# A change to a kernel

A Trainium2 kernel in Tile for eight cores. Each change is traced through the code before it is run; then its result is given, and at the end why.

## The inputs

From the reference program:

~~~python
D_MODEL = 2048
BATCH = 1
SEQ = 256
DEPTH = 1
F32 = jnp.float32
CHUNK = 64
N_META = 16
N_MIXERS = 3
CONV_WIDTH = 31
MLA_HEADS = D_MODEL // 128
MLA_Q_LORA = D_MODEL // 4
MLA_KV_LORA = D_MODEL // 8
MLA_NOPE = 128
MLA_ROPE = 64
MLA_V = 128
ROPE_THETA = 10000.0
Q_BLOCK = 128
HGRN_HEAD_DIM = 128
HGRN_HEADS = D_MODEL // HGRN_HEAD_DIM
HGRN_BLOCK = 16
N_EXPERTS = 32
N_GROUPS = 4
EXPERTS_PER_GROUP = N_EXPERTS // N_GROUPS
TOP_K = 2
EXPERT_FF = D_MODEL // 4
MOE_BLOCK = 256
DEEPNORM_ALPHA = (2 * DEPTH) ** 0.25
DEEPNORM_BETA = (8 * DEPTH) ** -0.25
N_CONV_LAYERS = len(range(0, DEPTH, N_MIXERS))
N_MLA_LAYERS = len(range(1, DEPTH, N_MIXERS))
N_HGRN_LAYERS = len(range(2, DEPTH, N_MIXERS))
LN_EPS = 1e-5
RMS_EPS = 1e-6
kernel_name = 'hybrid_chunk_causal_conv_mla_hgrn2_moe'
~~~

The reference program's inputs, by name, type and shape, before any split over the cores:

~~~text
x: bfloat16 [1, 256, 2048]
meta_tokens: bfloat16 [16, 2048]
ln_mix_g: bfloat16 [1, 2048]
ln_mix_b: bfloat16 [1, 2048]
ln_ffn_g: bfloat16 [1, 2048]
ln_ffn_b: bfloat16 [1, 2048]
conv_pw1_w: bfloat16 [1, 2048, 4096]
conv_pw1_b: bfloat16 [1, 4096]
conv_dw_w: bfloat16 [1, 31, 2048]
conv_dw_b: bfloat16 [1, 2048]
conv_ln_g: bfloat16 [1, 2048]
conv_ln_b: bfloat16 [1, 2048]
conv_pw2_w: bfloat16 [1, 2048, 2048]
conv_pw2_b: bfloat16 [1, 2048]
mla_wdq: bfloat16 [0, 2048, 512]
mla_q_norm_g: bfloat16 [0, 512]
mla_wuq: bfloat16 [0, 512, 3072]
mla_wdkv: bfloat16 [0, 2048, 320]
mla_kv_norm_g: bfloat16 [0, 256]
mla_wukv: bfloat16 [0, 256, 4096]
mla_wo: bfloat16 [0, 2048, 2048]
hgrn_w_in: bfloat16 [0, 2048, 8192]
hgrn_lb_logits: bfloat16 [1, 2048]
hgrn_norm_g: bfloat16 [0, 128]
hgrn_wo: bfloat16 [0, 2048, 2048]
router_w: bfloat16 [2048, 32]
router_b: bfloat16 [32]
moe_w_gate: bfloat16 [1, 32, 2048, 512]
moe_w_up: bfloat16 [1, 32, 2048, 512]
moe_w_down: bfloat16 [1, 32, 512, 2048]
~~~

## The kernel

This version passes the check below. Lines that stand in the diff are not repeated here, as marked.

~~~python
import contextlib
from concourse import bass, mybir
BF = mybir.dt.bfloat16
F32 = mybir.dt.float32
AF = mybir.ActivationFunctionType
ALU = mybir.AluOpType
AX = mybir.AxisListType
CORES = ("core_a", "core_b", "hbm")
D = 2048
T = 256
L = 272
NM = 16
KT = 16
W = 31
FF = 512
C = 64
ALPHA = 2.0 ** 0.25
# ... lines 18 to 24 stand in the diff
    def tile(self, shape, dtype, name):
        n = 4 if dtype == F32 else 2
        for x in shape[1:]:
            n *= x
        t = self.pool.tile(shape, dtype, name=name, offset=self.at)
        self.at += -(-n // 32) * 32
        return t
def input_shard_spec():
    return {
        "conv_dw_w": (None, None, CORES),
        "conv_dw_b": (None, CORES),
        "conv_ln_g": (None, CORES),
        "conv_ln_b": (None, CORES),
        "conv_pw2_w": (None, None, CORES),
        "conv_pw2_b": (None, CORES),
        "moe_w_gate": (None, CORES, None, None),
        "moe_w_up": (None, CORES, None, None),
        "moe_w_down": (None, CORES, None, None),
    }
def kernel(tc, ins, outs):
    nc = tc.nc
    V, S, G, PE, SP = nc.vector, nc.scalar, nc.gpsimd, nc.tensor, nc.sync
    out = outs[0]
    with (
        tc.sbuf_pool(name="keep", bufs=1) as keep,
        tc.sbuf_pool(name="wa", bufs=NA) as wa,
        tc.sbuf_pool(name="moe", bufs=2) as moe,
        tc.psum_pool(name="ps", bufs=8) as psum,
        contextlib.ExitStack() as outer,
# ... lines 54 to 62 stand in the diff
        identb = keep.tile([128, 128], BF, name="identb")
# ... lines 64 to 74 stand in the diff
        bsel = keep.tile([4, 128], BF, name="bsel")
        vec4 = keep.tile([4, 4, 512], BF, name="vec4")
        lnv = keep.tile([128, 4, 512], BF, name="lnv")
        gcon = keep.tile([128, 32], F32, name="gcon")
        bcon = keep.tile([128, 32], F32, name="bcon")
# ... lines 80 to 86 stand in the diff
        xt = keep.tile([128, KT, 4 * C], BF, name="xt")
        G.memset(identf[:], 0.0)
        G.affine_select(out=identf[:], in_=identf[:], compare_op=ALU.not_equal, fill=1.0, base=0,
# ... lines 90 to 101 stand in the diff
                cc.wait_inc(cc.sems[i], inc, acquire=[acq if acq is not None else dst])
            chunk_no = [0]
            def chunk(src):
                i = chunk_no[0] % (NA + NB)
                chunk_no[0] += 1
                wt = (wa if i < NA else wb).tile([128, 512], BF, tag="w", name=f"w{chunk_no[0]}")
                SP.dma_start(out=wt[:], in_=src)
                return wt
            if True:
                cl = outer.enter_context(tc.sbuf_pool(name="cl", bufs=1))
                conv, late = Bump(cl), Bump(cl)
                early_cm = tc.sbuf_pool(name="early", bufs=1)
                early = early_cm.__enter__()
                xin = early.tile([128, 2, D], BF, name="xin")
                meta = early.tile([NM, D], BF, name="meta")
                w1 = early.tile([128, KT, 2, 256], BF, name="w1")
                w2 = conv.tile([128, KT, 256], BF, name="w2")
                sm = early.tile([104, 128], BF, name="sm")
                rw = conv.tile([128, KT, 32], BF, name="rw")
                gb2 = conv.tile([128, 2, KT], BF, name="gb2")
# ... lines 122 to 131 stand in the diff
                            out=w1[:, kk * 4:(kk + 1) * 4, ag, :],
# ... lines 133 to 151 stand in the diff
                        in_=ins["x"][0, :, bass.ds(pid * 256, 256)].rearrange("(s t p) f -> t s p f", t=2, p=16)[t])
                SP.dma_start(out=b2[:], in_=ins["conv_pw2_b"][0, :].partition_broadcast(128))
                SP.dma_start(out=rw[:], in_=ins["router_w"][:, :].rearrange("(p k) e -> p k e", k=KT))
                SP.dma_start(out=rwo[:], in_=ins["router_w"][bass.ds(pid * 256, 256), :].rearrange("(c p) e -> p c e", p=128))
                SP.dma_start(out=gb2[:, 0], in_=ins["ln_mix_g"][0, :].rearrange("(p k) -> p k", k=KT))
                SP.dma_start(out=gb2[:, 1], in_=ins["ln_mix_b"][0, :].rearrange("(p k) -> p k", k=KT))
                SP.dma_start(out=rbias[:], in_=ins["router_b"][:].partition_broadcast(128))
                for i, n in enumerate(["ln_mix_g", "ln_mix_b", "ln_ffn_g", "ln_ffn_b"]):
                    SP.dma_start(out=vec4[:, i, :], in_=ins[n][0, :].rearrange("(b f) -> b f", f=512))
                G.memset(upper[:], 0.0)
# ... lines 162 to 174 stand in the diff
                    tp = ps(f"tp{g0}", (128, 3, L), BF)
# ... lines 176 to 203 stand in the diff
                    V.scalar_tensor_tensor(out=u[:, c, 14:14 + L], in0=p1[0][c][:], scalar=cst[:, 62 + c:63 + c],
# ... lines 205 to 236 stand in the diff
                    for t in range(2):
                        PE.matmul(pbb[:, q, t * 128:(t + 1) * 128], lhsT=cs[:, q, t:t + 1].to_broadcast([128, 128]),
                                  rhs=identf[:], start=(q == 0 and t == 0), stop=True, skip_group_check=True)
# ... lines 240 to 245 stand in the diff
                for c in range(2):
                    gsc, bsc = cst[:, 68 + c:69 + c], cst[:, 70 + c:71 + c]
                    S.activation(sg2[:, c], dlt[:, c], AF.Sigmoid, bias=bsc, scale=gsc)
                    V.tensor_scalar(out=dlt[:, c], in0=dlt[:, c], scalar1=gsc, scalar2=bsc, op0=ALU.mult, op1=ALU.add)
                    V.tensor_tensor(out=act[:, c].rearrange("q (t s p) -> q s t p", t=2, p=16),
# ... lines 251 to 256 stand in the diff
                gmix = cst[:, 72:88]
                gown = conv.tile([128, 2], F32, name="gown")
                V.tensor_copy(gown[:], cst[:, bass.ds(pidv * 2 + 72, 2)])
                for c in range(2):
                    V.tensor_scalar(out=grw[:, c], in0=rwo[:, c], scalar1=gown[:, c:c + 1], scalar2=None, op0=ALU.mult)
                pg = ps("pgcon", (128, 2, 32))
                for i in range(2):
                    for k in range(KT):
                        PE.matmul(pg[:, i], lhsT=gb2[:, i, k:k + 1].to_broadcast([128, 128]), rhs=rw[:, k, :],
# ... lines 266 to 271 stand in the diff
                V.tensor_reduce(out=red16[:], in_=identf[:].rearrange("m (r p) -> m p r", p=16), axis=AX.X, op=ALU.add)
                for t in range(2):
                    V.tensor_copy(red[:, t, t * 16:(t + 1) * 16], red16[:])
                    V.tensor_copy(own[:, t, t * 16:(t + 1) * 16], identb[:, bass.ds(pidv * 16, 16)])
                q32 = conv.tile([128, 32], F32, name="q32")
                V.tensor_reduce(out=q32[:], in_=identf[:].rearrange("m (b j) -> m j b", j=32), axis=AX.X, op=ALU.add)
                V.tensor_copy(quad[:].rearrange("m (b j) -> m b j", j=32), q32[:].unsqueeze(1).to_broadcast([128, 4, 32]))
                for i in range(4):
                    pl = ps(f"plnv{i}")
                    PE.matmul(pl[:], lhsT=bsel[:], rhs=vec4[:, i, :], start=True, stop=True)
# ... lines 282 to 288 stand in the diff
                        lh = every1[:, k // 2, k % 2, t * 128:(t + 1) * 128]
                        PE.matmul(pm[:], lhsT=lh, rhs=w2[:, k, :], start=(k == 0), stop=(k == KT - 1))
# ... lines 291 to 297 stand in the diff
                    hT = conv.tile([128, 2, 128], F32, name=f"hT{t}")
                    S.copy(hT[:], ph[:])
                    pl = ps(f"plog{t}", (128, 32))
# ... lines 301 to 362 stand in the diff
                ml = late.tile([128, 2, 4], BF, name="ml")
                gl = late.tile([128, 2, 4], F32, name="gl")
                V.tensor_copy(ml[:], oh1[:].rearrange("p t g e -> p t (g e)")[:, :, bass.ds(pidv * 4, 4)])
                V.tensor_tensor(out=gl[:], in0=sc[:].rearrange("p t g e -> p t (g e)")[:, :, bass.ds(pidv * 4, 4)],
                                in1=gmx[:].unsqueeze(2).to_broadcast([128, 2, 4]), op=ALU.mult)
                pp = ps("ppos", (128, 2, 4))
                PE.matmul(pp[:], lhsT=upper[:], rhs=ml[:], start=True, stop=False, skip_group_check=True)
                PE.matmul(pp[:, 1], lhsT=onesb[:], rhs=ml[:, 0], start=False, stop=True, skip_group_check=True)
                pos = late.tile([128, 2, 4], F32, name="pos")
                V.tensor_scalar(out=pos[:], in0=ml[:], scalar1=-1000.0, scalar2=1000.0, op0=ALU.mult, op1=ALU.add)
                V.tensor_tensor(out=pos[:], in0=pos[:], in1=pp[:], op=ALU.add)
                selm = late.tile([128, 2, 4, C], BF, name="selm")
                sgm = late.tile([128, 2, 4, C], BF, name="sgm")
# ... lines 376 to 382 stand in the diff
                    if k % 2 == 0:
                        V.tensor_scalar(out=xt[:, k], in0=px[:], scalar1=cst[:, 72 + k:73 + k], scalar2=cst[:, 88 + k:89 + k],
# ... lines 385 to 401 stand in the diff
                                PE.matmul(pe[:, gu, j], lhsT=wt[:, j * 128:(j + 1) * 128], rhs=xt[:, k, e * C:(e + 1) * C],
                                          start=(k == 0 and gu == 0 and j == 0), stop=(k == KT - 1), skip_group_check=True)
                    sgx = moe.tile([128, 4, C], F32, name="sgx")
                    ht = late.tile([128, 4, C], BF, name=f"ht{e}")
                    S.activation(sgx[:], pe[:, 0], AF.Sigmoid)
                    V.tensor_tensor(out=sgx[:], in0=sgx[:], in1=pe[:, 0], op=ALU.mult)
                    V.tensor_tensor(out=ht[:], in0=sgx[:], in1=pe[:, 1], op=ALU.mult)
                    hts.append(ht)
                pz = ps("pz")
                for b in range(4):
                    for t in range(2):
                        PE.matmul(pz[b * 32:(b + 1) * 32, :], lhsT=own[:, t, :], rhs=z[:, t, b * 512:(b + 1) * 512],
                                  start=(t == 0), stop=(t == 1), tile_position=(0, 32 * b))
                V.tensor_tensor(out=base[:], in0=pz[:], in1=lnv[:, 0], op=ALU.mult)
                V.tensor_tensor(out=base[:], in0=base[:], in1=lnv[:, 1], op=ALU.add)
                V.tensor_scalar(out=base[:], in0=base[:], scalar1=ALPHA, scalar2=None, op0=ALU.mult)
                fin = ps("fin")
                for b in range(4):
                    ys = []
                    for pr in range(2):
                        py = ps(f"py{b}{pr}")
                        for k in range(4):
                            for h in range(2):
                                e = 2 * pr + h
                                wt = chunk(ins["moe_w_down"][0, e, k * 128:(k + 1) * 128, b * 512:(b + 1) * 512])
                                PE.matmul(py[h * C:(h + 1) * C, :], lhsT=hts[e][:, k, :], rhs=wt[:], start=(k == 0),
                                          stop=(k == 3), tile_position=(0, h * C), skip_group_check=True)
                        y = moe.tile([128, 512], BF, name=f"y{pr}")
                        if pr == 0:
                            S.copy(y[:], py[:])
                        else:
                            V.tensor_copy(y[:], py[:])
                        ys.append(y)
                    yp = late.tile([128, 2, 512], BF, name=f"yp{b}")
                    for t in range(2):
                        pq = ps(f"pq{b}{t}")
                        for pr in range(2):
                            PE.matmul(pq[:], lhsT=sgt[:, pr, t, :], rhs=ys[pr][:], start=(pr == 0), stop=(pr == 1))
                        if t == 0:
# ... lines 441 to 447 stand in the diff
                f = late.tile([128, 512], F32, name="f")
                fsq = late.tile([128, 512], F32, name="fsq")
                fst = late.tile([128, 2], F32, name="fst")
                V.scalar_tensor_tensor(out=f[:], in0=fin[:], scalar=1.0, in1=base[:], op0=ALU.mult, op1=ALU.add,
                                       accum_out=fst[:, 0:1])
                S.activation(fsq[:], f[:], AF.Square, accum_out=fst[:, 1:2])
                pf = ps("pf", (128, 2))
                PE.matmul(pf[:], lhsT=quad[:], rhs=fst[:], start=True, stop=True)
                fm = late.tile([128, 2], F32, name="fm")
                fr = late.tile([128, 1], F32, name="fr")
                V.tensor_scalar(out=fm[:], in0=pf[:], scalar1=1.0 / D, scalar2=None, op0=ALU.mult)
                V.tensor_tensor(out=fr[:], in0=fm[:, 0:1], in1=fm[:, 0:1], op=ALU.mult)
                V.tensor_tensor(out=fr[:], in0=fm[:, 1:2], in1=fr[:], op=ALU.subtract)
                V.tensor_scalar(out=fr[:], in0=fr[:], scalar1=LN_EPS, scalar2=None, op0=ALU.add)
                G.tensor_tensor(out=fr[:], in0=fr[:], in1=mhalf[:, 0:1], op=ALU.pow)
# ... lines 463 to 469 stand in the diff
                        out=out[0].rearrange("(s j) (b f) -> b j s f", j=32, f=512)[b],
                        in_=every3[b * 32:(b + 1) * 32, :, :],
                    )
~~~

## The check

Each version is built for the chip and then run in the instruction-level simulator with its race detector on. The run must end, and the outputs must be finite and agree with the reference within bounds. A version can fail by a data race, a semaphore race, a deadlock, NaN or inf, wrong values, a read of memory that it has not written, or a refusal by the build. The simulator fills memory that was never written with NaN and refuses most reads of bytes that still belong to an earlier tile. Tile gives a tile its slot at its first write; tiles of one tag take their slots in the order in which the code first writes them, while other ready work may be reordered; a deadlock over slots is found when the kernel is built.

## Change 1, to the kernel above

~~~diff
--- before.py
+++ after.py
@@ -18,7 +18,6 @@
 LN_EPS = 1e-5
 NA = 44
 NB = 52
-MSG = 162
 class Bump:
     def __init__(self, pool):
         self.pool, self.at = pool, 0
@@ -54,9 +53,10 @@
     ):
         def ps(name, shape=(128, 512), dt=F32):
             return psum.tile(list(shape), dt, tag="ps", name=name)
-        every0 = keep.tile([8, 512], F32, name="every0")
+        every0 = keep.tile([128, 8, 4], F32, name="every0")
         every1 = keep.tile([128, 8, 2, T], BF, name="every1")
-        every2 = keep.tile([128, 8, 2, MSG], F32, name="every2")
+        everyh = [keep.tile([128, 8, T], BF, name=f"everyh{t}") for t in range(2)]
+        every2 = keep.tile([128, 8, 2, 34], F32, name="every2")
         rc = [keep.tile([128, 2, 512], BF, name=f"rc{b}") for b in range(4)]
         every3 = keep.tile([128, 8, 512], BF, name="every3")
         cst = keep.tile([128, 104], F32, name="cst")
@@ -64,11 +64,9 @@
         identf = keep.tile([128, 128], F32, name="identf")
         onesb = keep.tile([128, 128], BF, name="onesb")
         mhalf = keep.tile([128, 2], F32, name="mhalf")
-        onesf = keep.tile([8, 128], F32, name="onesf")
         upper = keep.tile([128, 128], BF, name="upper")
         iota_s = keep.tile([128, C], F32, name="iota_s")
-        key8 = keep.tile([128, 8], F32, name="key8")
-        key4 = keep.tile([128, 4], F32, name="key4")
+        iota8 = keep.tile([128, 8], F32, name="iota8")
         red = keep.tile([128, 2, 32], BF, name="red")
         own = keep.tile([128, 2, 32], BF, name="own")
         quad = keep.tile([128, 128], F32, name="quad")
@@ -80,7 +78,8 @@
         rbias = keep.tile([128, 32], BF, name="rbias")
         grw = keep.tile([128, 2, 32], F32, name="grw")
         hres = keep.tile([128, 2, T], F32, name="hres")
-        msg = keep.tile([128, 2, MSG], F32, name="msg")
+        msh = keep.tile([128, 2, T], BF, name="msh")
+        msf = keep.tile([128, 2, 34], F32, name="msf")
         base = keep.tile([128, 512], F32, name="base")
         z = keep.tile([128, 2, D], BF, name="z")
         sgt = keep.tile([128, 2, 2, 128], BF, name="sgt")
@@ -90,12 +89,13 @@
                         pattern=[[-1, 128]], channel_multiplier=1)
         V.tensor_copy(identb[:], identf[:])
         V.memset(onesb[:], 1.0)
-        V.memset(onesf[:], 1.0)
+        wide = keep.tile([128, 512], BF, name="wide")
+        V.memset(wide[:], 0.0)
         G.memset(mhalf[:], -0.5)
         with tc.collective(
             replica_groups=[list(range(8))],
-            shared_outs=[every0[:], every1[:], every2[:], *[r[:] for r in rc], every3[:]],
-            sems=8,
+            shared_outs=[every0[:], every1[:], everyh[0][:], everyh[1][:], every2[:], *[r[:] for r in rc], every3[:]],
+            sems=10,
         ) as cc:
             def send(i, dst, src, acq=None, **kw):
                 inc = cc.remote_dma_broadcast_einops(dst, src, remote_sem=cc.sems[i], **kw)
@@ -122,10 +122,20 @@
                 rwo = conv.tile([128, 2, 32], BF, name="rwo")
                 xres = conv.tile([128, 2, T], BF, name="xres")
                 b2 = conv.tile([128, T], BF, name="b2")
-                SP.dma_start(out=xin[:, 0], in_=ins["x"][0, 0:128, :])
-                SP.dma_start(out=xin[:, 1], in_=ins["x"][0, 128:256, :])
-                SP.dma_start(out=meta[:], in_=ins["meta_tokens"][:, :])
                 pid = SP.partition_id()
+                S.dma_start(out=xin[:, 0], in_=ins["x"][0, 0:128, :])
+                S.dma_start(out=xin[:, 1], in_=ins["x"][0, 128:256, :])
+                S.dma_start(out=meta[:], in_=ins["meta_tokens"][:, :])
+                for c in range(2):
+                    S.dma_start(out=sm[c * 31:(c + 1) * 31, :], in_=ins["conv_dw_w"][0, :, c * 128:(c + 1) * 128])
+                for ag in range(2):
+                    SP.dma_start(out=sm[62 + 2 * ag:64 + 2 * ag, :],
+                                 in_=ins["conv_pw1_b"][0, bass.ds(pid * 256 + ag * D, 256)].rearrange("(c p) -> c p", p=128))
+                S.dma_start(out=sm[66:68, :], in_=ins["conv_dw_b"][0, :].rearrange("(c p) -> c p", p=128))
+                S.dma_start(out=sm[68:70, :], in_=ins["conv_ln_g"][0, :].rearrange("(c p) -> c p", p=128))
+                S.dma_start(out=sm[70:72, :], in_=ins["conv_ln_b"][0, :].rearrange("(c p) -> c p", p=128))
+                S.dma_start(out=sm[72:88, :], in_=ins["ln_mix_g"][0, :].rearrange("(c p) -> c p", p=128))
+                S.dma_start(out=sm[88:104, :], in_=ins["ln_mix_b"][0, :].rearrange("(c p) -> c p", p=128))
                 for kk in range(4):
                     for ag in range(2):
                         SP.dma_start(
@@ -133,19 +143,9 @@
                             in_=ins["conv_pw1_w"][0, kk * 512:(kk + 1) * 512, bass.ds(pid * 256 + ag * D, 256)].rearrange(
                                 "(k p) f -> p k f", p=128),
                         )
-                pida = S.partition_id()
-                for c in range(2):
-                    S.dma_start(out=sm[c * 31:(c + 1) * 31, :], in_=ins["conv_dw_w"][0, :, c * 128:(c + 1) * 128])
-                for ag in range(2):
-                    S.dma_start(out=sm[62 + 2 * ag:64 + 2 * ag, :],
-                                in_=ins["conv_pw1_b"][0, bass.ds(pida * 256 + ag * D, 256)].rearrange("(c p) -> c p", p=128))
-                S.dma_start(out=sm[66:68, :], in_=ins["conv_dw_b"][0, :].rearrange("(c p) -> c p", p=128))
-                S.dma_start(out=sm[68:70, :], in_=ins["conv_ln_g"][0, :].rearrange("(c p) -> c p", p=128))
-                S.dma_start(out=sm[70:72, :], in_=ins["conv_ln_b"][0, :].rearrange("(c p) -> c p", p=128))
-                S.dma_start(out=sm[72:88, :], in_=ins["ln_mix_g"][0, :].rearrange("(c p) -> c p", p=128))
-                S.dma_start(out=sm[88:104, :], in_=ins["ln_mix_b"][0, :].rearrange("(c p) -> c p", p=128))
-                SP.dma_start(out=w2[:, 0:8], in_=ins["conv_pw2_w"][0, 0:1024, :].rearrange("(k p) f -> p k f", p=128))
-                SP.dma_start(out=w2[:, 8:16], in_=ins["conv_pw2_w"][0, 1024:2048, :].rearrange("(k p) f -> p k f", p=128))
+                for kk in range(4):
+                    SP.dma_start(out=w2[:, kk * 4:(kk + 1) * 4],
+                                 in_=ins["conv_pw2_w"][0, kk * 512:(kk + 1) * 512, :].rearrange("(k p) f -> p k f", p=128))
                 for t in range(2):
                     SP.dma_start(
                         out=xres[:, t],
@@ -162,13 +162,17 @@
                 G.affine_select(out=upper[:], in_=upper[:], compare_op=ALU.is_gt, fill=1.0, base=1,
                                 pattern=[[-1, 128]], channel_multiplier=1)
                 G.iota(iota_s[:], pattern=[[1, C]], base=0, channel_multiplier=0, allow_small_or_imprecise_dtypes=True)
-                G.iota(key8[:], pattern=[[-1, 8]], base=8, channel_multiplier=0, allow_small_or_imprecise_dtypes=True)
-                G.iota(key4[:], pattern=[[-1, 4]], base=4, channel_multiplier=0, allow_small_or_imprecise_dtypes=True)
+                G.iota(iota8[:], pattern=[[1, 8]], base=0, channel_multiplier=0, allow_small_or_imprecise_dtypes=True)
                 G.memset(bsel[:], 1.0)
                 G.affine_select(out=bsel[:], in_=bsel[:], compare_op=ALU.is_ge, fill=0.0, base=0,
                                 pattern=[[1, 128]], channel_multiplier=-32)
                 G.affine_select(out=bsel[:], in_=bsel[:], compare_op=ALU.is_ge, fill=0.0, base=31,
                                 pattern=[[-1, 128]], channel_multiplier=32)
+                pwarm = ps("pwarm")
+                sgd = early.tile([128, 1], F32, name="sgd")
+                S.activation(sgd[:], mhalf[:, 0:1], AF.Sigmoid)
+                for i in range(6):
+                    PE.matmul(pwarm[:], lhsT=onesb[:], rhs=wide[:], start=True, stop=True)
                 xT = early.tile([128, KT, L], BF, name="xT")
                 for g0 in range(0, KT, 3):
                     n = min(3, KT - g0)
@@ -176,28 +180,36 @@
                     for i in range(n):
                         k = g0 + i
                         cs = slice(k * 128, (k + 1) * 128)
-                        PE.transpose(tp[:, i, 0:16], meta[:, cs], identb[0:16, 0:16])
                         PE.transpose(tp[:, i, 16:144], xin[:, 0, cs], identb[:])
                         PE.transpose(tp[:, i, 144:272], xin[:, 1, cs], identb[:])
+                        PE.transpose(tp[:, i, 0:16], meta[:, cs], identb[0:16, 0:16])
                     if (g0 // 3) % 2 == 0:
                         V.tensor_copy(xT[:, g0:g0 + n, :], tp[:, 0:n, :])
                     else:
                         S.copy(xT[:, g0:g0 + n, :], tp[:, 0:n, :])
-                tps = ps("tps", (128, 104), BF)
-                PE.transpose(tps[:], sm[:], identb[0:104, 0:104])
-                V.tensor_copy(cst[:], tps[:])
+                    if g0 == 3:
+                        tps = ps("tps", (128, 104), BF)
+                        PE.transpose(tps[:], sm[:], identb[0:104, 0:104])
+                        V.tensor_copy(cst[:], tps[:])
                 dg = early.tile([128, 2 * W, 128], BF, name="dg")
                 for j in range(2 * W):
-                    eng = G if j % 3 == 2 else V
-                    eng.tensor_scalar(out=dg[:, j, :], in0=identb[:], scalar1=cst[:, j:j + 1], scalar2=None, op0=ALU.mult)
+                    dj, sj = dg[:, j, :], cst[:, j:j + 1]
+                    if j % 8 in (2, 6):
+                        G.tensor_scalar(out=dj, in0=identb[:], scalar1=sj, scalar2=None, op0=ALU.mult)
+                    elif j % 8 in (0, 4):
+                        S.activation(dj, identb[:], AF.Copy, scale=sj)
+                    else:
+                        V.tensor_scalar(out=dj, in0=identb[:], scalar1=sj, scalar2=None, op0=ALU.mult)
                 u = early.tile([128, 2, 14 + L], BF, name="u")
                 G.memset(u[:, :, 0:14], 0.0)
                 p1 = [[ps(f"p1_{ag}{c}", (128, L)) for c in range(2)] for ag in range(2)]
-                for k in range(KT):
-                    for ag in range(2):
-                        for c in range(2):
-                            PE.matmul(p1[ag][c][:], lhsT=w1[:, k, ag, c * 128:(c + 1) * 128], rhs=xT[:, k, :],
-                                      start=(k == 0), stop=(k == KT - 1))
+                lag = 5
+                for kk in range(KT + lag):
+                    for c, k in ((0, kk), (1, kk - lag)):
+                        if 0 <= k < KT:
+                            for ag in range(2):
+                                PE.matmul(p1[ag][c][:], lhsT=w1[:, k, ag, c * 128:(c + 1) * 128], rhs=xT[:, k, :],
+                                          start=(k == 0), stop=(k == KT - 1))
                 sg = early.tile([128, 2, L], F32, name="sg")
                 for c in range(2):
                     S.activation(sg[:, c], p1[1][c][:], AF.Sigmoid, bias=cst[:, 64 + c:65 + c])
@@ -205,32 +217,31 @@
                                            in1=sg[:, c], op0=ALU.add, op1=ALU.mult)
                 v = conv.tile([128, 2, T], F32, name="v")
                 vv = conv.tile([128, 2, 2, T], BF, name="vv")
-                pst = ps("pst", (1, 512))
+                pst = ps("pst", (128, 2, 2))
                 for c in range(2):
                     pc = ps(f"pc{c}", (128, T))
                     for j in range(W):
                         PE.matmul(pc[:], lhsT=dg[:, c * W + j, :], rhs=u[:, c, j:j + T], start=(j == 0), stop=(j == W - 1))
+                    S.activation(vv[:, c, 1], pc[:], AF.Square, bias=cst[:, 66 + c:67 + c])
                     V.tensor_scalar(out=v[:, c], in0=pc[:], scalar1=cst[:, 66 + c:67 + c], scalar2=None, op0=ALU.add)
-                    S.activation(vv[:, c, 0], pc[:], AF.Identity, bias=cst[:, 66 + c:67 + c])
-                    S.activation(vv[:, c, 1], pc[:], AF.Square, bias=cst[:, 66 + c:67 + c])
-                for c in range(2):
-                    PE.matmul(pst[:], lhsT=onesb[:, 0:1], rhs=vv[:, c], start=(c == 0), stop=(c == 1))
+                    V.tensor_copy(vv[:, c, 0], v[:, c])
+                    for q in (1, 0):
+                        for t in range(2):
+                            PE.matmul(pst[:, q, t:t + 1], lhsT=vv[:, c, q, t * 128:(t + 1) * 128], rhs=onesb[:, 0:1],
+                                      start=(c == 0 and q == 1 and t == 0), stop=(c == 1), skip_group_check=True)
                 early_cm.__exit__(None, None, None)
                 wb = outer.enter_context(tc.sbuf_pool(name="wb", bufs=NB, reuse_waits="tile"))
-                srow = conv.tile([1, 512], F32, name="srow")
-                V.tensor_copy(srow[:], pst[:])
-                send(0, every0[:], srow[:], repeat="R p f -> S (R p) f")
-                pb = ps("pb", (128, 2, 2))
-                for q in range(2):
-                    for t in range(2):
-                        PE.matmul(pb[:, q, t:t + 1], lhsT=every0[:, q * T + t * 128:q * T + (t + 1) * 128],
-                                  rhs=onesf[:, 0:1], start=(q == 0 and t == 0), stop=True, skip_group_check=True)
+                srow = conv.tile([128, 4], F32, name="srow")
+                V.tensor_copy(srow[:], pst[:].rearrange("p q t -> p (q t)"))
+                send(0, every0[:], srow[:], repeat="R p f -> S p R f")
+                css = conv.tile([128, 4], F32, name="css")
+                V.tensor_reduce(out=css[:], in_=every0[:].rearrange("p r f -> p f r"), axis=AX.X, op=ALU.add)
                 cs = conv.tile([128, 2, 2], F32, name="cs")
                 cv = conv.tile([128, 2], F32, name="cv")
-                V.tensor_scalar(out=cs[:], in0=pb[:], scalar1=1.0 / D, scalar2=None, op0=ALU.mult)
-                V.tensor_tensor(out=cv[:], in0=cs[:, 0], in1=cs[:, 0], op=ALU.mult)
-                V.tensor_tensor(out=cv[:], in0=cs[:, 1], in1=cv[:], op=ALU.subtract)
-                V.tensor_scalar(out=cv[:], in0=cv[:], scalar1=LN_EPS, scalar2=None, op0=ALU.add)
+                V.tensor_scalar(out=cs[:, 0], in0=css[:, 0:2], scalar1=1.0 / D, scalar2=None, op0=ALU.mult)
+                V.tensor_tensor(out=cv[:], in0=css[:, 0:2], in1=css[:, 0:2], op=ALU.mult)
+                V.scalar_tensor_tensor(out=cv[:], in0=css[:, 2:4], scalar=float(D), in1=cv[:], op0=ALU.mult, op1=ALU.subtract)
+                V.tensor_scalar(out=cv[:], in0=cv[:], scalar1=1.0 / D / D, scalar2=LN_EPS, op0=ALU.mult, op1=ALU.add)
                 G.tensor_tensor(out=cs[:, 1], in0=cv[:], in1=mhalf[:], op=ALU.pow)
                 pbb = ps("pbb", (128, 2, T))
                 for q in range(2):
@@ -240,6 +251,7 @@
                 dlt = conv.tile([128, 2, T], F32, name="dlt")
                 for c in range(2):
                     V.tensor_tensor(out=dlt[:, c], in0=v[:, c], in1=pbb[:, 0], op=ALU.subtract)
+                for c in range(2):
                     V.tensor_tensor(out=dlt[:, c], in0=dlt[:, c], in1=pbb[:, 1], op=ALU.mult)
                 act = conv.tile([128, 2, T], BF, name="act")
                 sg2 = conv.tile([128, 2, T], F32, name="sg2")
@@ -251,6 +263,8 @@
                                     in0=dlt[:, c].rearrange("q (s t p) -> q s t p", t=2, p=16),
                                     in1=sg2[:, c].rearrange("q (s t p) -> q s t p", t=2, p=16), op=ALU.mult)
                 send(1, every1[:], act[:], repeat="R p c t -> S p R c t")
+                for i in range(12):
+                    PE.matmul(pwarm[:], lhsT=act[:, 0, 0:128], rhs=wide[:], start=True, stop=True)
                 for t in range(2):
                     V.scalar_tensor_tensor(out=hres[:, t], in0=xres[:, t], scalar=ALPHA, in1=b2[:], op0=ALU.mult, op1=ALU.add)
                 pidv = V.partition_id()
@@ -266,6 +280,8 @@
                                   start=(k == 0), stop=(k == KT - 1))
                 V.tensor_copy(gcon[:], pg[:, 0])
                 V.tensor_copy(bcon[:], pg[:, 1])
+                for c in range(2):
+                    V.scalar_tensor_tensor(out=grw[:, c], in0=gcon[:], scalar=-1.0 / D, in1=grw[:, c], op0=ALU.mult, op1=ALU.add)
                 V.memset(red[:], 0.0)
                 V.memset(own[:], 0.0)
                 red16 = conv.tile([128, 16], F32, name="red16")
@@ -282,7 +298,6 @@
                     S.copy(lnv[:, i], pl[:])
                 hp = conv.tile([128, 2, T], F32, name="hp")
                 hsq = conv.tile([128, 2, T], F32, name="hsq")
-                msf = msg[:, :, 128:162]
                 for t in range(2):
                     pm = ps(f"pm{t}", (128, T))
                     for k in range(KT):
@@ -291,7 +306,8 @@
                     V.scalar_tensor_tensor(out=hp[:, t], in0=pm[:], scalar=1.0, in1=hres[:, t], op0=ALU.mult, op1=ALU.add,
                                            accum_out=msf[:, t, 0:1])
                     S.activation(hsq[:, t], hp[:, t], AF.Square, accum_out=msf[:, t, 1:2])
-                    V.tensor_copy(msg[:, t, 0:128].bitcast(BF), hp[:, t])
+                    V.tensor_copy(msh[:, t], hp[:, t])
+                    send(2 + t, everyh[t][:], msh[:, t], repeat="R p f -> S p R f")
                     ph = ps(f"ph{t}", (128, 2, 128))
                     for c in range(2):
                         PE.transpose(ph[:, c], hp[:, t, c * 128:(c + 1) * 128], identf[:])
@@ -301,62 +317,61 @@
                     for c in range(2):
                         PE.matmul(pl[:], lhsT=hT[:, c], rhs=grw[:, c], start=(c == 0), stop=(c == 1))
                     V.tensor_copy(msf[:, t, 2:34], pl[:])
-                send(2, every2[:], msg[:], repeat="R p t f -> S p R t f")
+                send(4, every2[:], msf[:], repeat="R p t f -> S p R t f")
             if True:
-                st = late.tile([128, 2, 34], F32, name="st")
-                V.tensor_reduce(out=st[:], in_=every2[:, :, :, 128:162].rearrange("p r t f -> p t f r"),
-                                axis=AX.X, op=ALU.add)
-                mean = late.tile([128, 2], F32, name="mean")
+                sst = late.tile([128, 2, 2], F32, name="sst")
+                raw = late.tile([128, 2, 32], F32, name="raw")
+                V.tensor_reduce(out=sst[:], in_=every2[:, :, :, 0:2].rearrange("p r t f -> p t f r"), axis=AX.X, op=ALU.add)
                 rstd = late.tile([128, 2], F32, name="rstd")
                 tm = late.tile([128, 2], F32, name="tm")
-                V.tensor_scalar(out=mean[:], in0=st[:, :, 0], scalar1=1.0 / D, scalar2=None, op0=ALU.mult)
-                V.tensor_tensor(out=tm[:], in0=mean[:], in1=mean[:], op=ALU.mult)
-                V.scalar_tensor_tensor(out=rstd[:], in0=st[:, :, 1], scalar=1.0 / D, in1=tm[:], op0=ALU.mult, op1=ALU.subtract)
-                V.tensor_scalar(out=rstd[:], in0=rstd[:], scalar1=LN_EPS, scalar2=None, op0=ALU.add)
-                G.tensor_tensor(out=rstd[:], in0=rstd[:], in1=mhalf[:], op=ALU.pow)
+                nmr = late.tile([128, 2], F32, name="nmr")
+                V.tensor_tensor(out=tm[:], in0=sst[:, :, 0], in1=sst[:, :, 0], op=ALU.mult)
+                V.scalar_tensor_tensor(out=tm[:], in0=sst[:, :, 1], scalar=float(D), in1=tm[:], op0=ALU.mult, op1=ALU.subtract)
+                V.tensor_scalar(out=tm[:], in0=tm[:], scalar1=1.0 / D / D, scalar2=LN_EPS, op0=ALU.mult, op1=ALU.add)
+                G.tensor_tensor(out=rstd[:], in0=tm[:], in1=mhalf[:], op=ALU.pow)
+                V.tensor_reduce(out=raw[:], in_=every2[:, :, :, 2:34].rearrange("p r t f -> p t f r"), axis=AX.X, op=ALU.add)
                 lg = late.tile([128, 2, 32], F32, name="lg")
                 sc = late.tile([128, 2, 4, 8], F32, name="sc")
                 sel = late.tile([128, 2, 4, 8], F32, name="sel")
-                t1 = late.tile([128, 2, 4, 8], F32, name="t1")
                 oh1 = late.tile([128, 2, 4, 8], F32, name="oh1")
                 oh2 = late.tile([128, 2, 4, 8], F32, name="oh2")
-                mx1 = late.tile([128, 2, 4], F32, name="mx1")
-                mx2 = late.tile([128, 2, 4], F32, name="mx2")
-                kx = late.tile([128, 2, 4], F32, name="kx")
+                m8 = late.tile([128, 2, 4, 8], F32, name="m8")
+                i8 = late.tile([128, 2, 4, 8], mybir.dt.uint32, name="i8")
+                gs = late.tile([128, 2, 8], F32, name="gs")
+                g8 = late.tile([128, 2, 8], F32, name="g8")
+                gi = late.tile([128, 2, 8], mybir.dt.uint32, name="gi")
+                goh = late.tile([128, 2, 4], F32, name="goh")
                 gmx = late.tile([128, 2], F32, name="gmx")
-                for t in range(2):
-                    V.tensor_scalar(out=lg[:, t], in0=gcon[:], scalar1=mean[:, t:t + 1], scalar2=None, op0=ALU.mult)
-                V.tensor_tensor(out=lg[:], in0=st[:, :, 2:34], in1=lg[:], op=ALU.subtract)
-                for t in range(2):
-                    V.scalar_tensor_tensor(out=lg[:, t], in0=lg[:, t], scalar=rstd[:, t:t + 1], in1=bcon[:], op0=ALU.mult,
+                G.memset(gs[:], -1e30)
+                for t in range(2):
+                    V.scalar_tensor_tensor(out=lg[:, t], in0=raw[:, t], scalar=rstd[:, t:t + 1], in1=bcon[:], op0=ALU.mult,
                                            op1=ALU.add)
+                V.scalar_tensor_tensor(out=nmr[:], in0=sst[:, :, 0], scalar=-1.0 / D, in1=rstd[:], op0=ALU.mult, op1=ALU.mult)
                 S.activation(sc[:].rearrange("p t g e -> p t (g e)"), lg[:], AF.Sigmoid)
                 V.tensor_tensor(out=sel[:].rearrange("p t g e -> p t (g e)"), in0=sc[:].rearrange("p t g e -> p t (g e)"),
                                 in1=rbias[:].unsqueeze(1).to_broadcast([128, 2, 32]), op=ALU.add)
                 for t in range(2):
-                    V.tensor_scalar(out=z[:, t].rearrange("p (r f) -> p r f", r=8), in0=every2[:, :, t, 0:128].bitcast(BF),
-                                    scalar1=mean[:, t:t + 1], scalar2=rstd[:, t:t + 1], op0=ALU.subtract, op1=ALU.mult)
+                    S.activation(z[:, t], everyh[t][:].rearrange("p r f -> p (r f)"), AF.Identity, bias=nmr[:, t:t + 1],
+                                 scale=rstd[:, t:t + 1])
                 def b8(a):
                     return a.unsqueeze(3).to_broadcast([128, 2, 4, 8])
-                key8b = key8[:].unsqueeze(1).unsqueeze(1).to_broadcast([128, 2, 4, 8])
-                def first_max(src, mx, oh):
-                    V.tensor_reduce(out=mx[:], in_=src[:], axis=AX.X, op=ALU.max)
-                    V.tensor_tensor(out=oh[:], in0=src[:], in1=b8(mx[:]), op=ALU.is_equal)
-                    V.tensor_tensor(out=oh[:], in0=oh[:], in1=key8b, op=ALU.mult)
-                    V.tensor_reduce(out=kx[:], in_=oh[:], axis=AX.X, op=ALU.max)
-                    V.tensor_tensor(out=oh[:], in0=key8b, in1=b8(kx[:]), op=ALU.is_equal)
-                first_max(sel, mx1, oh1)
-                V.scalar_tensor_tensor(out=t1[:], in0=oh1[:], scalar=-16.0, in1=sel[:], op0=ALU.mult, op1=ALU.add)
-                first_max(t1, mx2, oh2)
-                V.tensor_tensor(out=mx1[:], in0=mx1[:], in1=mx2[:], op=ALU.add)
-                V.tensor_reduce(out=gmx[:], in_=mx1[:], axis=AX.X, op=ALU.max)
-                key4b = key4[:].unsqueeze(1).to_broadcast([128, 2, 4])
-                V.tensor_tensor(out=mx1[:], in0=mx1[:], in1=gmx[:].unsqueeze(2).to_broadcast([128, 2, 4]), op=ALU.is_equal)
-                V.tensor_tensor(out=mx1[:], in0=mx1[:], in1=key4b, op=ALU.mult)
-                V.tensor_reduce(out=gmx[:], in_=mx1[:], axis=AX.X, op=ALU.max)
-                V.tensor_tensor(out=mx1[:], in0=key4b, in1=gmx[:].unsqueeze(2).to_broadcast([128, 2, 4]), op=ALU.is_equal)
+                for t in range(2):
+                    for g in range(4):
+                        V.max(out=m8[:, t, g], in_=sel[:, t, g])
+                V.tensor_tensor(out=gs[:, :, 0:4], in0=m8[:, :, :, 0], in1=m8[:, :, :, 1], op=ALU.add)
+                for t in range(2):
+                    for g in range(4):
+                        V.max_index(out=i8[:, t, g], in_max=m8[:, t, g], in_values=sel[:, t, g])
+                    V.max(out=g8[:, t], in_=gs[:, t])
+                for t in range(2):
+                    V.max_index(out=gi[:, t], in_max=g8[:, t], in_values=gs[:, t])
+                iota8b = iota8[:].unsqueeze(1).unsqueeze(1).to_broadcast([128, 2, 4, 8])
+                V.tensor_tensor(out=oh1[:], in0=iota8b, in1=b8(i8[:, :, :, 0]), op=ALU.is_equal)
+                V.tensor_tensor(out=oh2[:], in0=iota8b, in1=b8(i8[:, :, :, 1]), op=ALU.is_equal)
+                V.tensor_tensor(out=goh[:], in0=iota8[:, 0:4].unsqueeze(1).to_broadcast([128, 2, 4]),
+                                in1=gi[:, :, 0:1].to_broadcast([128, 2, 4]), op=ALU.is_equal)
                 V.tensor_tensor(out=oh1[:], in0=oh1[:], in1=oh2[:], op=ALU.add)
-                V.tensor_tensor(out=oh1[:], in0=oh1[:], in1=b8(mx1[:]), op=ALU.mult)
+                V.tensor_tensor(out=oh1[:], in0=oh1[:], in1=b8(goh[:]), op=ALU.mult)
                 V.tensor_tensor(out=sc[:], in0=sc[:], in1=oh1[:], op=ALU.mult)
                 V.tensor_reduce(out=gmx[:], in_=sc[:].rearrange("p t g e -> p t (g e)"), axis=AX.X, op=ALU.add)
                 V.reciprocal(gmx[:], gmx[:])
@@ -376,7 +391,14 @@
                 for t in range(2):
                     V.tensor_tensor(out=selm[:, t], in0=iota_s[:].unsqueeze(1).to_broadcast([128, 4, C]),
                                     in1=pos[:, t].unsqueeze(2).to_broadcast([128, 4, C]), op=ALU.is_equal)
-                for k in range(KT):
+                pt = ps("psgt", (128, 2, 2, 128), BF)
+                for t in range(2):
+                    V.tensor_tensor(out=sgm[:, t], in0=selm[:, t], in1=gl[:, t].unsqueeze(2).to_broadcast([128, 4, C]),
+                                    op=ALU.mult)
+                    for pr in range(2):
+                        PE.transpose(pt[:, pr, t], sgm[:, t, 2 * pr:2 * pr + 2, :].rearrange("p e s -> p (e s)"), identb[:])
+                V.tensor_copy(sgt[:], pt[:])
+                def gather(k):
                     px = ps(f"px{k}", (128, 4 * C))
                     for t in range(2):
                         PE.matmul(px[:], lhsT=z[:, t, k * 128:(k + 1) * 128], rhs=selm[:, t], start=(t == 0), stop=(t == 1))
@@ -385,17 +407,15 @@
                                         op0=ALU.mult, op1=ALU.add)
                     else:
                         S.activation(xt[:, k], px[:], AF.Identity, bias=cst[:, 88 + k:89 + k], scale=cst[:, 72 + k:73 + k])
-                pt = ps("psgt", (128, 2, 2, 128), BF)
-                for t in range(2):
-                    V.tensor_tensor(out=sgm[:, t], in0=selm[:, t], in1=gl[:, t].unsqueeze(2).to_broadcast([128, 4, C]),
-                                    op=ALU.mult)
-                    for pr in range(2):
-                        PE.transpose(pt[:, pr, t], sgm[:, t, 2 * pr:2 * pr + 2, :].rearrange("p e s -> p (e s)"), identb[:])
-                V.tensor_copy(sgt[:], pt[:])
                 hts = []
+                ahead = 3
                 for e in range(4):
                     pe = ps(f"pe{e}", (128, 2, 4, C))
-                    for k in range(KT):
+                    for k in range(-ahead if e == 0 else 0, KT):
+                        if e == 0 and k + ahead < KT:
+                            gather(k + ahead)
+                        if k < 0:
+                            continue
                         for gu, nm in enumerate(("moe_w_gate", "moe_w_up")):
                             wt = chunk(ins[nm][0, e, k * 128:(k + 1) * 128, :])
                             for j in range(4):
@@ -441,7 +461,7 @@
                             S.copy(yp[:, t], pq[:])
                         else:
                             V.tensor_copy(yp[:, t], pq[:])
-                    send(3 + b, rc[b][:], yp[:], rearrange="R (S p) t f -> S (R p) t f")
+                    send(5 + b, rc[b][:], yp[:], rearrange="R (S p) t f -> S (R p) t f")
                     for t in range(2):
                         PE.matmul(fin[b * 32:(b + 1) * 32, :], lhsT=red[:, t, :], rhs=rc[b][:, t, :], start=(t == 0),
                                   stop=(t == 1), tile_position=(0, 32 * b), skip_group_check=True)
@@ -463,7 +483,7 @@
                 V.scalar_tensor_tensor(out=f[:], in0=f[:], scalar=fm[:, 0:1], in1=lnv[:, 2], op0=ALU.subtract, op1=ALU.mult)
                 o = late.tile([128, 512], BF, name="o")
                 V.scalar_tensor_tensor(out=o[:], in0=f[:], scalar=fr[:, 0:1], in1=lnv[:, 3], op0=ALU.mult, op1=ALU.add)
-                send(7, every3[:], o[:], repeat="R p f -> S p R f")
+                send(9, every3[:], o[:], repeat="R p f -> S p R f")
                 for b in range(4):
                     eng = SP if b % 2 == 0 else S
                     eng.dma_start(
~~~

### Trace

1. Hunks in diff order.
- `MSG` goes.
- `every0` becomes `[128, 8, 4]`; two `everyh` tiles arrive; `every2` shrinks to 34 columns.
- `onesf`, `key8` and `key4` go; `iota8` arrives.
- `msg` splits into `msh` and `msf`.
- `wide` is added; `shared_outs` grows and `sems` goes from 8 to 10.
- Input DMAs move between SP and S; `w2` loads in four pieces.
- `pwarm` and `sgd` are added; the transposes and `tps` are reordered.
- The `dg` work is shared over G, S and V; `p1` runs with `lag = 5`.
- The statistics go into `pst` `[128, 2, 2]` and then `css`.
- `grw` absorbs the mean term.
- `everyh[t]` is sent inside the loop on semaphores 2 and 3.
- The router uses `V.max` and `V.max_index`, with new `late` tiles, two of them uint32.
- `z` is built on S; the gather interleaves with expert 0; semaphore indices shift.

2. Semaphores. The sends use 0, 1, `2 + t` = 2 and 3, 4, `5 + b` = 5 to 8, and 9. That is ten different indices against `sems=10`. Each destination has its own index and stands in `shared_outs`. The body of `send` waits on `cc.sems[i]` with the destination as the acquired buffer. No index is shared, so no other send's increment can meet a wait.

3. Are the `pst` flags right? For c=0 the first matmul is q=1, t=0 with `start=True`, which clears the bits of that bank over all four quadrants. The other three columns then meet clear bits and overwrite. For c=1 all four add. The Trainium skill's PSUM page gives exactly this idiom: `first_mm` only on the first matmul, with disjoint columns. The output is 128 tokens by 1 and `f = 2q + t`, so `css[:, 0:2]` holds sums and `css[:, 2:4]` holds squares. The variance is (D·ss − s²)/D² + eps, which is right.

4. Does `pwarm` starve the eight PSUM slots? It is first written before the transposes and last written after `act`, so one slot is held throughout. With `p1` holding four and `pst` one, room remains for two `pc` tiles. Strict rotation over slots would block, but `fin` is held from b=0 to b=3 while twelve later `py` and `pq` tiles pass through the same tag, so slots come from a free pool. The operands `onesb`, `wide` and `act` are all written earlier. Closed.

5. `p1` with lag. At kk=0 only c=0, k=0 runs; at kk=5 c=0, k=5 and c=1, k=0 run; at kk=20 only c=1, k=15 runs. Each group is in its own bank, with start at k=0 and stop at k=15. Closed.

6. The router algebra. `grw` becomes grw − gcon/D, so the summed product equals the old raw − mean·gcon, and `gcon` is copied from `pg` before that line. `nmr` is −mean·rstd, so the S activation on `everyh[t]` gives the old `z`. The order `(r f)` matches the broadcast `S p R f`. Closed.

7. The new `late` tiles are placed by `Bump.tile`, whose element size is `n = 4 if dtype == F32 else 2`. What does that give for `mybir.dt.uint32`? It gives 2, though a uint32 takes 4 bytes. The next offset is `self.at += -(-n // 32) * 32`, so a uint32 tile advances by half its real size. The offsets are summed from 0, as `late = Bump(cl)` starts there:
- `sst` 0, `raw` 32, `rstd` 288, `tm` 320, `nmr` 352.
- `lg` 384, `sc` 640, `sel` 896, `oh1` 1152, `oh2` 1408, `m8` 1664.
- `i8` at 1920: 64 elements, really 256 bytes to 2176, but the advance is 128.
- `gs` at 2048 to 2112 and `g8` at 2112 to 2176, both inside `i8`.
- `gi` at 2176: 16 elements, really 64 bytes to 2240, but the advance is 32.
- `goh` at 2208 to 2240, inside the second half of `gi`.
- `gmx` at 2240.

The absolute base does not matter, since the overlaps are relative.

8. What do the overlaps do? `conv` and `late` already place tiles of one pool over each other, so the scheme relies on a later tile waiting until the earlier one at those bytes is released. A tile takes its place at its first write.

For `gi` and `goh`, the first write of `goh` is `V.tensor_tensor(out=goh[:], ..., in1=gi[:, :, 0:1]...)`, with op `is_equal`. That instruction needs bytes 2208 to 2240, which belong to `gi` until its last reader is done. The last reader of `gi` is this same instruction. It therefore waits on its own completion, and no reordering removes that.

9. For `i8`, `gs` and `g8`: `gs` is written first by `G.memset(gs[:], -1e30)` and lives until `V.max_index(out=gi[:, t], in_max=g8[:, t], in_values=gs[:, t])`. In code order `i8` is first written before `g8`. If places were granted in that order, `i8` would wait for `gs`, `gs` for `g8`, and `g8` for `i8`. Because the names differ, the scheduler may put `g8` and `gi` first, after which `i8` could follow. So this cycle is avoidable, while the one in step 8 is not.

10. If overlapping tiles were not made to wait, what would follow? `i8[:, 1]` lies at 2048 to 2176, over `gs` and `g8`. The t=1 `max_index` writes would replace group sums before `V.max(out=g8[:, 1], ...)` reads them, and the simulator would refuse such a read as another tile's bytes. That is the second-best reading.

11. The remaining places. The mixed `is_equal` of fp32 `iota8` and uint32 indices is exact, as the Vector engine converts integers to fp32. `V.max` and `max_index` run on eight contiguous values, and `gs` columns 4 to 7 are filled by the memset. For gather with `ahead = 3`, k runs from −3 and issues gathers 0, 1, 2; at k=0 gather 3; at k=12 gather 15; each `xt[:, k]` is written before its matmul. `keep` shrinks: `every2` plus `everyh` is 2176 + 8192 = 10368, as before, and `wide` adds 1024 against 1920 saved on `every0` and 512 on `onesf`.

12. Weighing. The arithmetic, semaphores and PSUM flags hold. The fault is the half-size step for uint32 in `Bump.tile`. The certain consequence is `goh` needing the bytes of `gi` in the very instruction that reads `gi`, which should surface as a slot deadlock at build time. A refusal over stale bytes is less likely, and a builder check on overlap less likely still. The forecast is a deadlock.

Verdict before the run: it deadlocks (chance of passing: 5 in 100).

### Result

The version deadlocked.

~~~text
concourse.bass_interp.DeadlockException: Deadlock detected!
Tile w97_1432 (needed by I-1433, InstDMACopy from kernel.py::108) is waiting for a slot of tag 'w' of pool 'wa' (bufs=44); all of that tag's slots are held by w10_860, w11_870, w12_876, w13_886, w14_892, w15_902, w16_908, w17_918, w18_924, w19_934, w1_790, w20_940, w21_950, w22_956, w23_966, w24_972, w25_982, w26_988, w27_994, w28_1000, w29_1006, w2_796, w30_1012, w31_1018, w32_1024, w33_1036, w34_1042, w35_1048, w36_1054, w37_1060, w38_1066, w39_1072, w3_806, w40_1078, w41_1084, w42_1090, w43_1096, w44_1102, w4_812, w5_822, w6_828, w7_838, w8_844, w9_854.
Tile w141_1682 (needed by I-1683, InstDMACopy from kernel.py::108) is waiting for a slot of tag 'w' of pool 'wb' (bufs=52); all of that tag's slots are held by w45_1108, w46_1114, w47_1120, w48_1126, w49_1132, w50_1138, w51_1144, w52_1150, w53_1156, w54_1162, w55_1168, w56_1174, w57_1180, w58_1186, w59_1192, w60_1198, w61_1204, w62_1210, w63_1216, w64_1222, w65_1234, w66_1240, w67_1246, w68_1252, w69_1258, w70_1264, w71_1270, w72_1276, w73_1282, w74_1288, w75_1294, w76_1300, w77_1306, w78_1312, w79_1318, w80_1324, w81_1330, w82_1336, w83_1342, w84_1348, w85_1354, w86_1360, w87_1366, w88_1372,  [cut]
Tile i8_708 (needed by I-731, InstMaxIndex from kernel.py::364) is waiting for a slot of tag 'offset=1920 bytes=256 bufs=1 align_bytes=32' of pool 'cl' (bufs=1); live tiles on the bytes of that tag's free slots: gs_709.
If the tiles on a line above must be live at the same time, raise bufs= for their tag or give some of them another tag.
If tiles on the same bytes must be live at the same time, give one of them other bytes, for example with offset= or a larger ring window.
Core 0, ins I-735, InstMax from kernel.py::365 deadlocked waiting for instruction I-731, InstMaxIndex from kernel.py::364 to start in instruction I-735
[cut]
~~~

## Trying a fix

Step 7 found it: `Bump.tile` counts uint32 as two bytes. The message shows step 9's cycle binding: `i8` (I-731, 256 bytes at 1920) waits for live `gs`, while I-735, the `V.max` into `g8`, waits for I-731. The true width cures `gi` and `goh` too.

~~~diff
--- before.py
+++ after.py
@@ -23,5 +23,5 @@
         self.pool, self.at = pool, 0
     def tile(self, shape, dtype, name):
-        n = 4 if dtype == F32 else 2
+        n = 2 if dtype == BF else 4
         for x in shape[1:]:
             n *= x
~~~

With four bytes for uint32, `i8` ends at 2176 where `gs` begins, and `gi` ends before `goh`. Later `late` offsets move up by 160 bytes, while the printed `conv` tiles still reach further, so the pool should not grow. The `w` waits should follow from the stalled router. What remains is a fault that the deadlock hid, such as in `max_index` or the new sends; the trace finds none there. Chance of passing: 85 in 100.

The patched version passed the check.

The pass confirms that the uint32 width in `Bump.tile` was the cause; the patched version was not run on a chip. The patch cures the fault, gives up nothing of the change and adds no order. The overlap of `gi` and `goh` goes with the same line, but no run tested it alone. The forecast's "move up by 160 bytes" holds from `goh` on; `gs`, `g8` and `gi` move by 128.

## Why change 1 failed

The deciding rule is how Tile treats overlapping tiles placed by offset: it keeps their first writes in program order, and each waits for the last use of the tiles written earlier on its bytes. `i8` is first written before `g8`, so `g8` had to wait for `i8`, `i8` for `gs`, and `gs` for the `V.max` into `g8` that reads it.

The rule is settled from the tools' source, and the message agrees with it. Before the change the printed `Bump` tiles were BF or F32, for which the old line was right.

On a chip. The build stops while the instructions are being ordered, so no program exists and nothing reaches a chip.

The trace in hindsight. The root cause, in step 7, was right, but the wrong pair was ranked as the blocking one. Step 7 decided the case; its offsets recount correctly.

Step 9 is false in "this cycle is avoidable": the cycle through `i8`, `gs` and `g8` that it described is the one reported. Its "the scheduler may put `g8` and `gi` first" was a guess; the two first writes of `i8` and `g8` share bytes and keep program order, so `g8` cannot go first.

Step 12 accordingly named `goh` and `gi` instead. Their overlap, 2208 to 2240, is real, but the printed part of the message does not list it, and it was not run on its own. The patched version lacks it, as `gi` then spans 2304 to 2368. The result settles step 10's doubt: overlapping tiles are made to wait.

To carry over. When a change brings a new dtype into a hand-written offset allocator, recompute its bytes per element and lay out the following tiles. For any overlap, take the tiles in the program order of their first writes and check whether a use of the earlier tile is the later tile's first write itself or must come after it, for example by its data or through the wait of another overlapping tile.
